# A change to a kernel

A Trainium2 kernel in raw Bass. Each change is traced through the code before it is run; then its result is given, and at the end why.

## The inputs

From the reference program:

~~~python
D_MODEL = 1024
BATCH = 1
SEQ = 512
DEPTH = 2
N_MIXERS = 2
N_RET_LAYERS = (DEPTH + 1) // 2
N_DSA_LAYERS = DEPTH // 2
D_FF = 2816
RMS_EPS = 1e-6
RET_HEADS = 4
RET_DK = D_MODEL // RET_HEADS
RET_DV = 2 * RET_DK
RET_CHUNK = 128
ROT_BASE = 10000.0
RET_IN = 2 * RET_HEADS * RET_DK + 2 * RET_HEADS * RET_DV
DSA_HEADS = 8
DSA_HEAD_DIM = D_MODEL // DSA_HEADS
DSA_Q_RANK = 256
DSA_KV_RANK = 256
IDX_HEADS = 8
IDX_DIM = 64
TOPK_MAX = 256
Q_BLOCK = 128
DSA_IN = DSA_Q_RANK + DSA_KV_RANK + IDX_DIM + IDX_HEADS
kernel_name = 'hybrid_retention_dsa_macaron'
_drawn_inputs = setup_inputs
def setup_inputs(seed: int = 0) -> dict:
    key = jax.random.key(seed)
    ks = iter(jax.random.split(key, 32))
    def w(shape, fan_in):
        return jax.random.normal(next(ks), shape, jnp.float32) * (fan_in ** -0.5)
    def gain(shape):
        return 1.0 + 0.02 * jax.random.normal(next(ks), shape, jnp.float32)
    NR, ND = N_RET_LAYERS, N_DSA_LAYERS
    return {
        'x': jax.random.normal(next(ks), (BATCH, SEQ, D_MODEL), jnp.float32),
        'norm_ffn1': gain((DEPTH, D_MODEL)),
        'w_ffn1_in': w((DEPTH, D_MODEL, 2 * D_FF), D_MODEL),
        'w_ffn1_out': w((DEPTH, D_FF, D_MODEL), D_FF),
        'norm_mix': gain((DEPTH, D_MODEL)),
        'norm_ffn2': gain((DEPTH, D_MODEL)),
        'w_ffn2_in': w((DEPTH, D_MODEL, 2 * D_FF), D_MODEL),
        'w_ffn2_out': w((DEPTH, D_FF, D_MODEL), D_FF),
        'ret_w_in': w((NR, D_MODEL, RET_IN), D_MODEL),
        'ret_w_out': w((NR, RET_HEADS * RET_DV, D_MODEL), RET_HEADS * RET_DV),
        'dsa_w_in': w((ND, D_MODEL, DSA_IN), D_MODEL),
        'dsa_q_norm': gain((ND, DSA_Q_RANK)),
        'dsa_kv_norm': gain((ND, DSA_KV_RANK)),
        'dsa_w_uq': w((ND, DSA_Q_RANK, DSA_HEADS * DSA_HEAD_DIM), DSA_Q_RANK),
        'dsa_w_qidx': w((ND, DSA_Q_RANK, IDX_HEADS * IDX_DIM), DSA_Q_RANK),
        'dsa_kidx_g': gain((ND, IDX_DIM)),
        'dsa_kidx_b': 0.02 * jax.random.normal(next(ks), (ND, IDX_DIM), jnp.float32),
        'dsa_w_uk': w((ND, DSA_KV_RANK, DSA_HEADS, DSA_HEAD_DIM), DSA_KV_RANK),
        'dsa_w_uv': w((ND, DSA_KV_RANK, DSA_HEADS, DSA_HEAD_DIM), DSA_KV_RANK),
        'dsa_w_out': w((ND, DSA_HEADS * DSA_HEAD_DIM, D_MODEL), DSA_HEADS * DSA_HEAD_DIM),
        'final_norm': gain((D_MODEL,)),
    }
def setup_inputs(seed=0):
    import zlib
    import numpy as np
    out = dict(_drawn_inputs(seed))
    spreads = {}
    factors = {'norm_ffn1': 3.043,
     'norm_ffn2': 4.071,
     'dsa_q_norm': 5.059,
     'dsa_kv_norm': 8.0,
     'dsa_kidx_g': 5.427,
     'dsa_kidx_b': 5.04,
     'final_norm': 2.95}
    for name, (base, spread) in spreads.items():
        noise = np.random.default_rng([zlib.crc32(name.encode()), seed]).standard_normal(out[name].shape)
        drawn = base * np.exp(spread * noise) if base else spread * noise
        out[name] = __import__('jax').numpy.asarray(drawn.astype(out[name].dtype))
    for name, factor in factors.items():
        out[name] = (out[name] * factor).astype(out[name].dtype)
    return out
~~~

## The kernel

This version passes the check below. Parts that the changes do not touch are left out, as marked.

~~~python
from contextlib import ExitStack
import numpy as np
import concourse.bass as bass
from concourse import mybir
P = 128
D_MODEL, SEQ, D_FF = 1024, 512, 2816
EPS = 1e-6
CHUNKS = D_MODEL // P
BLOCKS = SEQ // P
FF_TILES = D_FF // P
RET_HEADS, RET_DK, RET_DV = 4, 256, 512
ROT_BASE = 10000.0
# ... lines 13 to 22 left out
HALF_TILES = FF_TILES // 2
OUT_UNIT = HALF_TILES * P
FFN_OUT_UNITS = 2 * CHUNKS
# ... lines 26 to 33 left out
SUBLAYERS = ("ffn", "ret", "ffn", "ffn", "dsa", "ffn")
N_PRODUCTS = 7
OUT_TILES = CHUNKS // 2
OUT_STEPS = N_PRODUCTS * OUT_TILES
UNITS_OF = {"ffn": OUT_STEPS, "ret": 0, "dsa": DSA_UNITS}
FIRST_UNIT = [sum(UNITS_OF[k] for k in SUBLAYERS[:s]) for s in range(len(SUBLAYERS) + 1)]
STATS = [("norm", _s) for _s in range(len(SUBLAYERS) + 1)]
HALF_CHUNKS, HALF_SEQ = CHUNKS // 2, SEQ // 2
GROUP_TILES = 4
GROUPS = FF_TILES // GROUP_TILES
# ... lines 44 to 50 left out
TURNED = 2 + 4 * GROUPS
OUT_PRODUCTS = ("x11w11", "x12w21", "S1T1", "S2T2", "S3T3", "x22T4", "S4w22")
OUT_QUARTERS = {"x11w11": "w11", "x12w21": "w21", "S4w22": "w22"}
T_SUMS = ("S1T1", "S2T2", "S3T3", "x22T4")
T_TERMS = {"S1T1": ("w11", "w12"), "S2T2": ("S1T1", "w22"), "S3T3": ("w12", "w22"), "x22T4": ("S2T2", "w21")}
# ... lines 56 to 110 left out
def build(nc, ctx, x_in, w_ffn_in, w_ffn_out, w_ret_in, w_ret_out, w_dsa, w_dsa_idx,
          gains_in, rotary_in, decay_in, out):
    LINE = 128
    base = (nc.sbuf_base + 63) // 64 * 64
    def at(name, offset, width, dtype=FP32):
        return nc.alloc_sbuf_tensor_at(name, [P, width], dtype, offset=offset)
    def row(name, offset, widths, dtype=FP32):
        tensors = []
        for n, width in enumerate(widths):
# ... lines 120 to 132 left out
    x_at = (small_end + LINE - 1) // LINE * LINE
    chunk = 4 * SEQ
    x_res = at("x_res", x_at, CHUNKS * SEQ)
    xn_hi = at("xn_hi", x_at + CHUNKS * chunk, CHUNKS * SEQ, FP32R)
    xn_lo = at("xn_lo", x_at + 2 * CHUNKS * chunk, CHUNKS * SEQ, FP32R)
    sums_at = x_at + 3 * CHUNKS * chunk
    SUM = HALF_CHUNKS * HALF_SEQ
    s_raw = [at(f"s_raw{n}", sums_at + 8 * SUM * n + 4 * SUM, SUM) for n in range(4)]
    s_lo = [at(f"s_lo{n}", sums_at + 8 * SUM * n + 4 * SUM, SUM, FP32R) for n in range(4)]
    s_hi = [at(f"s_hi{n}", sums_at + 8 * SUM * n, SUM, FP32R) for n in range(4)]
    gated_at = sums_at + 4 * 8 * SUM
    gated_raw = at("gated_raw", gated_at, FF_TILES * SEQ)
    gated_lo = at("gated_lo", gated_at, FF_TILES * SEQ, FP32R)
    room = gated_at + FF_TILES * chunk
    quad = [at(f"quad_{name}", room + 8192 * n, UNIT) for n, name in enumerate(QUADS)]
    part_at = [room + 4 * 8192 + 8192 * n for n in (2, 3, 1, 0)]
    part_hi = [at(f"part_hi{n}", part_at[n], PART, FP32R) for n in range(4)]
    part_lo = [at(f"part_lo{n}", part_at[n] + 4 * PART, PART, FP32R) for n in range(4)]
    post = room + 8 * 8192
    p1, u2, v, p5 = [[at(f"{name}_{t}", post + 4096 * n + chunk * t, SEQ) for t in range(2)]
                      for n, name in enumerate(("p1", "u2", "v", "p5"))]
    rest_gated = at("rest_gated", post + 4096, BLOCKS * 2 * P)
    square_sum = at("square_sum", post + 16384, SEQ)
    identity = at("identity", post + 16384 + chunk, P)
    ones = at("ones", post + 16384 + chunk + 4 * P, P)
    rest_at = {0: post, 2: sums_at + 16384, 3: sums_at + 16384, 5: room}
    rest_raw = {s: at(f"rest_raw{s}", a, 2 * UNIT) for s, a in rest_at.items()}
    out_size = 4 * OUT_UNIT
    place_size = 2 * out_size
# ... lines 162 to 169 stand in the diff
                "G": sums_at + 1024, "H": sums_at + 1024 + place_size, "J": left_lo_at[1]}
    assert left_size == place_size and left_lo_at[1] + left_size <= sums_at + 1024
    out_raw = {n: at(f"out_raw_{n}", a, OUT_UNIT) for n, a in place_at.items()}
    out_lo = {n: at(f"out_lo_{n}", a, OUT_UNIT, FP32R) for n, a in place_at.items()}
    out_hi = {n: at(f"out_hi_{n}", a + out_size, OUT_UNIT, FP32R) for n, a in place_at.items()}
    first_raw = [at(f"first_raw{n}", sums_at + 1024 + out_size * n, OUT_UNIT) for n in range(OUT_TILES)]
# ... lines 176 to 181 stand in the diff
    w_lo = row("w_lo", gated_at, [UNIT] * 2, FP32R)
    dsa_out_parts = [(at(f"dsa_out_hi{n}", x_at + (1 + n) * CHUNKS * chunk, UNIT, FP32R),
                      at(f"dsa_out_lo{n}", x_at + (1 + n) * CHUNKS * chunk + 4 * UNIT, UNIT, FP32R))
                     for n in range(2)]
    first_temp = at("first_temp", gated_at, CHUNKS * SEQ)
    sum_part = at("sum_part", gated_at + 12 * chunk, HALF_CHUNKS * HALF_SEQ)
    last_diagonal = at("last_diagonal", sums_at + HALF_CHUNKS * chunk, SEQ)
# ... lines 189 to 192 left out
    top = gated_at
    def place(name, width, dtype=FP32):
        nonlocal top
        t = at(name, top, width, dtype)
        top += (4 * width + 31) // 32 * 32
# ... lines 198 to 254 left out
    k_idx_hi, k_idx_lo = ([nc.alloc_sbuf_tensor_at(f"{name}{n}", [P, SEQ], FP32R, offset=k_at[i + n])
                           for n in range(2)] for name, i in (("k_idx_hi", 0), ("k_idx_lo", 2)))
    idx_copy = place("idx_copy", SEQ)
    dsa_square = place("dsa_square", SEQ)
    dsa_diagonal = place("dsa_diagonal", SEQ)
    assert top <= post + 16384
    squares_at = {"ffn": at("ffn_square", post + 3 * chunk, SEQ),
# ... lines 262 to 268 stand in the diff
    gains_loaded, rotary_loaded = sem("gains_loaded"), sem("rotary_loaded")
    x_squared = sem("x_squared")
    decay_loaded = sem("decay_loaded")
    raw_loaded = [sem(f"raw_loaded{n}") for n in range(2)] + [sem("uq_loaded")]
    w_hi_made, w_lo_made = sem("w_hi_made"), sem("w_lo_made")
    unit_done = sem("unit_done")
    half_done = sem("half_done")
    x_updated = sem("x_updated")
# ... lines 277 to 285 left out
    x_added = sem("x_added")
# ... lines 287 to 325 left out
    out_loaded = {place: sem(f"out_loaded_{place}") for place in sorted(set(OUT_PLACES))}
# ... lines 327 to 336 left out
    v_made, up1_made, up2_made = sem("v_made"), sem("up1_made"), sem("up2_made")
    gate1_summed, gate1_made, gate2_summed, gate2_made = (
        sem("gate1_summed"), sem("gate1_made"), sem("gate2_summed"), sem("gate2_made"))
    gated1_made, gated2_made = sem("gated1_made"), sem("gated2_made")
    gated_turned, gated_stored = sem("gated_turned"), sem("gated_stored")
# ... lines 342 to 374 left out
    def cols(t, i, width=SEQ):
        return t[:, bass.ts(i, width)]
    def tile(t, i):
        return t[:, i * P:(i + 1) * P]
# ... lines 379 to 402 left out
    def quarter_pair(f, quarter, dt):
        half, columns = {"w11": (0, 0), "w12": (0, 1), "w21": (1, 0), "w22": (1, 1)}[quarter]
        first = f * FFN_OUT_UNITS + 2 * (OUT_TILES * columns + dt)
        return w_ffn_out[first:first + 4].rearrange("(d h) p c -> p d h c", h=2)[:, :, half]
    def t_pair(f, name, dt):
        first = (f * len(T_SUMS) + T_SUMS.index(name)) * OUT_TILES + dt
# ... lines 409 to 422 left out
    def left_tiles(t, p, j):
        a, b = LEFT_BATCHES[p][j]
        return t[:, :].rearrange("p (n t) -> p n t", n=HALF_TILES)[:, a:b]
    def gated_tiles(t, half, tokens, a=0, b=HALF_TILES):
        tiles = t[:, :].rearrange("p (n t) -> p n t", n=FF_TILES)
        return tiles[:, HALF_TILES * half + a:HALF_TILES * half + b, HALF_SEQ * tokens:HALF_SEQ * (tokens + 1)]
    def left_raw(p, j):
        name = OUT_PRODUCTS[p]
        if name in ("S1T1", "S2T2"):
            return left_tiles(left_sum, p, j)
        half, tokens = {"x11w11": (0, 0), "x12w21": (1, 0), "S3T3": (0, 0), "x22T4": (1, 1), "S4w22": (1, 0)}[name]
        return gated_tiles(gated_raw, half, tokens, *LEFT_BATCHES[p][j])
    def left_low_of(p, j):
        name = OUT_PRODUCTS[p]
        if name in ("x11w11", "x12w21", "S1T1", "S2T2"):
# ... lines 438 to 460 stand in the diff
        return len(X_ADDS) * ffn_of(s) + x_adds(s).index(name) + 1
    def ffn_of(s):
        return SUBLAYERS[:s].count("ffn")
    def unit_loads(u):
        s = stage_of(u)
        n = u - FIRST_UNIT[s]
        before = sum(UNITS_OF[k] for k in SUBLAYERS[:s] if k != "ffn")
# ... lines 468 to 471 left out
    def w_space_free(engine, u):
        s = stage_of(u)
        n = u - FIRST_UNIT[s]
        if SUBLAYERS[s] != "ffn" and n < 2:
            engine.wait_ge(unit_done, FIRST_UNIT[s] - 2 * OUT_TILES)
# ... lines 477 to 554 left out
    def _(sp):
# ... lines 556 to 559 left out
        def load_first(u, source):
            sp.wait_ge(unit_done, FIRST_UNIT[stage_of(u)] - 2 * OUT_TILES)
# ... lines 562 to 570 left out
        def load_quad(s, g, n):
            f = ffn_of(s)
            at = {"w11": 0, "w21": 1, "w12": 2, "w22": 3}[QUADS[n]] * HALF_CHUNKS * P
            first = f * FF_TILES + GROUP_TILES * g
            source = w_ffn_in[first:first + GROUP_TILES].rearrange("u p c -> p u c")
            sp.dma_start(in_four(quad[n]), source[:, :, at:at + HALF_CHUNKS * P]).then_inc(quad_loaded[n], 16)
        for s, kind in enumerate(SUBLAYERS):
            u0, g0 = FIRST_UNIT[s], groups_before(s)
            if kind == "ffn":
# ... lines 580 to 583 left out
                elif SUBLAYERS[s - 1] == "ffn":
                    sp.wait_ge(unit_done, u0 - 2 * OUT_TILES)
                elif SUBLAYERS[s - 1] == "ret":
                    sp.wait_ge(ret_part_used, ret_product(RET_HEADS - 1, "S4w22"))
# ... lines 588 to 603 left out
                for g in range(GROUPS):
                    if g > 0:
                        sp.wait_ge(sums_made, 8 * (g0 + g))
                    load_quad(s, g, 0)
                    if g > 0:
                        sp.wait_ge(part_lo_made, parts + part_of(g - 1, PRODUCTS.index("S3T3"), 1) + 1)
                    load_quad(s, g, 1)
                    if g > 0:
                        sp.wait_ge(part_lo_made, parts + part_of(g - 1, PRODUCTS.index("S4w22"), 1) + 1)
                    load_quad(s, g, 2)
                    if g > 0:
                        sp.wait_ge(part_lo_made, parts + part_of(g - 1, PRODUCTS.index("x22T4"), 1) + 1)
# ... lines 616 to 618 left out
                for i in range(OUT_TILES):
                    last_in = "S2T2" if i < 2 else "S3T3"
                    sp.wait_ge(part_used, parts_through(f, GROUPS - 1, PRODUCTS.index(last_in)))
                    load_out_unit(i)
                for i in range(OUT_TILES, OUT_STEPS):
                    name, dt, before = out_name(i), i % OUT_TILES, out_before(i)
                    if OUT_PLACES[i] == "J":
                        sp.wait_ge(unit_done, u0 + out_count("S2T2") + OUT_TILES)
                    elif OUT_PLACES[i] == "F" and before is None:
                        sp.wait_ge(unit_done, u0 + out_count("S1T1") + OUT_TILES)
                    elif OUT_PLACES[i] in "GH" and before is None:
                        sp.wait_ge(w_lo_made, u0 + (2 if OUT_PLACES[i] == "G" else 4))
                    elif before is None:
                        sp.wait_ge(part_used, parts_through(f, GROUPS - 1, PRODUCTS.index("x22T4")))
# ... lines 633 to 637 left out
            elif kind == "ret":
                sp.wait_ge(unit_done, u0 - 2 * OUT_TILES)
# ... lines 640 to 726 left out
    def _(pool):
# ... lines 728 to 734 left out
        def sum_norm_squares(s, chunk_ready, square):
            before = squares_before(("norm", s))
            nc.gpsimd.memset(square_sum[:, :], 0.0).then_inc(squares_done, 1)
            def chunk(k):
# ... lines 739 to 751 left out
        for s, kind in enumerate(SUBLAYERS):
# ... lines 753 to 825 left out
            if kind == "ffn":
                f = ffn_of(s)
                def t_copy(name, dt):
                    first = T_TERMS[name][0]
# ... lines 830 to 837 left out
                def quads_in(g):
                    pool.wait_ge(quad_loaded[3], 16 * (GROUPS * f + g + 1))
# ... lines 840 to 862 left out
            sum_norm_squares(s + 1, lambda k: pool.wait_ge(x_updated, k + (CHUNKS * s + 1)), squares_at[kind])
        inverse_rms(("norm", len(SUBLAYERS)), r_col)
    @block.scalar
    def _(act):
        copy = ACT.Copy
        def split_unit(u, pair=0):
# ... lines 869 to 878 left out
            nc.scalar.activation(hi[:, :size], raw[:, :size], copy).then_inc(w_hi_made, 1)
        def split_part(f, h, source, ready=None):
# ... lines 881 to 884 left out
            nc.scalar.activation(in_four(part_hi[part_slot(h)]), source, copy).then_inc(part_hi_made, 1)
# ... lines 886 to 892 left out
        def split_ret(kind, h, i):
            n = ret_part(kind, h, i)
            source, of = ret_source(kind, h, i)
            if 2 <= n < 6:
                act.wait_ge(unit_done, FIRST_UNIT[SUBLAYERS.index("ret")] - (1 if n < 4 else 0))
# ... lines 898 to 901 left out
            elif kind == "g" and "T" in PRODUCTS[i // 2]:
                before = 2 * ("S1T1", "S2T2", "S3T3", "x22T4").index(PRODUCTS[i // 2])
                act.wait_ge(sums_made, 8 * (g0 + h) + before + i % 2 + 1)
            else:
                act.wait_ge(ret_quad_loaded[of], ret_load_count(of, (kind, h)))
            nc.scalar.activation(ret_part_bufs(kind, h, i)[0], source, copy).then_inc(ret_hi_made, 1)
# ... lines 908 to 910 left out
        def copy_broadcast(which, to):
            act.wait_ge(broadcast_done, broadcast_count(which))
            nc.scalar.activation(to[:, :], bank[STAT_BANK][:, :], copy).then_inc(r_ready, 1)
        def residual(s, d):
            act.wait_ge(x_updated, CHUNKS * s + 1 + d)
            stream_hi(s + 1, d)
        def scaled_copy(s, k):
            nc.scalar.activation(cols(ret_sum_part, k, HALF_SEQ), cols(x_res, HALF_CHUNKS + k)[:, HALF_SEQ:],
                                 copy, scale=gain(s, HALF_CHUNKS + k)).then_inc(x22_scaled, 1)
# ... lines 920 to 932 left out
        for s, kind in enumerate(SUBLAYERS):
            u0 = FIRST_UNIT[s]
            g0, m = groups_before(s), sums_before(s)
            last = s == len(SUBLAYERS) - 1
            if kind == "ffn":
# ... lines 938 to 943 left out
                for k in range(HALF_CHUNKS):
                    nc.scalar.activation(cols(sum_part, k, HALF_SEQ), cols(x_res, HALF_CHUNKS + k)[:, HALF_SEQ:],
                                         copy, scale=gain(s, HALF_CHUNKS + k)).then_inc(x22_scaled, 1)
# ... lines 947 to 953 left out
                def sum_hi(n):
                    nc.scalar.activation(s_hi[n][:, :], s_raw[n][:, :], copy).then_inc(s_hi_made, 1)
                def group_part(g, i, half):
                    n = {"x11w11": 0, "S1T1": 0, "S2T2": 0, "x12w21": 3, "S3T3": 1, "S4w22": 2, "x22T4": 3}
                    name = PRODUCTS[i]
                    if "T" in name:
                        before = 2 * ("S1T1", "S2T2", "S3T3", "x22T4").index(name)
                        ready = sums_made, sums0 + 8 * g + before + half + 1
                    else:
                        ready = quad_loaded[n[name]], 16 * (GROUPS * f + g + 1)
# ... lines 964 to 967 left out
                def copy_product(g, i, to, copied):
                    act.wait_ge(part_used, parts_through(f, g, i))
                    for t in range(2):
                        nc.scalar.activation(to[t][:, :], bank[(0, 4)[i] + t][:, :], copy).then_inc(copied, 1)
                def store_turned(g, half):
                    for n in range(2):
                        act.wait_ge(gated_turned, turned0 + 2 + 4 * g + 2 * half + n + 1)
# ... lines 975 to 981 stand in the diff
                        act.wait_ge(gated_turned, turned0 + n + 1)
                        nc.scalar.activation(cols(gated_raw, REST[n]), bank[6 + n][:, :], copy)\
                            .then_inc(gated_stored, 1)
                def rest_gate():
                    act.wait_ge(part_used, parts_through(f, 0, -1))
                    act.wait_ge(r_col_done, stat_count(("norm", s)))
                    for t in range(BLOCKS):
                        both = bank[(6, 7, 2, 3)[t]][:, :].rearrange("p (n a c) -> p n a c", n=2, a=2)
                        nc.scalar.activation(rest_of(t), both[:, :, 0, :], ACT.Silu, scale=r_col[:, t:t + 1])\
                            .then_inc(rest_gate_made, 1)
                def gate_1(g):
                    act.wait_ge(part_used, parts_through(f, g, PRODUCTS.index("x12w21")))
                    for t in range(2):
                        act.wait_ge(u2_made, 2 * (g0 + g) + t + 1)
                        nc.scalar.activation(p1[t][:, :], bank[t][:, :], ACT.Silu, scale=r_col[:, t:t + 1])\
                            .then_inc(gate1_made, 1)
                def gate_2(g):
                    for t in range(2):
                        act.wait_ge(gate2_summed, 2 * (g0 + g) + t + 1)
                        nc.scalar.activation(u2[t][:, :], u2[t][:, :], ACT.Silu, scale=r_col[:, 2 + t:3 + t])\
                            .then_inc(gate2_made, 1)
                def out_high(i):
                    if OUT_PLACES[i] == "A" and out_before(i) is None:
                        act.wait_ge(part_used, parts_through(f, GROUPS - 1, PRODUCTS.index("S4w22")))
                    elif OUT_PLACES[i] == "I":
                        act.wait_ge(part_used, parts_through(f, GROUPS - 1, PRODUCTS.index("S4w22")))
                        act.wait_ge(part_lo_made, parts_through(f, GROUPS - 1, PRODUCTS.index("x22T4")))
                    elif i < OUT_TILES:
                        act.wait_ge(part_used, parts_through(f, GROUPS - 1, PRODUCTS.index("x22T4")))
                        act.wait_ge(gated1_made, 2 * GROUPS * (f + 1))
                    act.wait_ge(out_loaded[OUT_PLACES[i]], loads_count(f, i))
                    raw, hi, _ = out_bufs(i)
                    nc.scalar.activation(hi[:, :], raw[:, :], copy).then_inc(w_hi_made, 1)
                def left_high(p, j):
                    name = OUT_PRODUCTS[p]
                    if name == "x11w11":
                        act.wait_ge(sums_made, sums0 + 8 * GROUPS)
                        act.wait_ge(part_lo_made, parts_through(f, GROUPS - 1, PRODUCTS.index("S3T3")))
                        if j > 0:
                            act.wait_ge(part_lo_made, parts_through(f, GROUPS - 1, PRODUCTS.index("S4w22")))
                        act.wait_ge(gated_stored, turned0 + 2 + 4 * 3)
                    elif name == "x12w21":
                        act.wait_ge(unit_done, u0 + OUT_PLACES.index("I") + 1)
                        act.wait_ge(gated_stored, turned0 + TURNED - 2)
                    else:
                        act.wait_ge(unit_done, u0 + out_count(OUT_PRODUCTS[p - 2]) + OUT_TILES)
# ... lines 1028 to 1031 left out
                def square(k):
                    done = squares_before(("norm", s + 1))
                    act.wait_ge(x_updated, CHUNKS * s + 1 + k)
# ... lines 1035 to 1053 left out
                for g in range(GROUPS):
# ... lines 1055 to 1068 left out
                    if g > 0:
                        act.wait_ge(gated1_made, 2 * (GROUPS * f + g))
# ... lines 1071 to 1159 left out
            elif kind == "ret":
                def sum_hi(n, made):
                    act.wait_ge(s_made, 13 * m + made)
                    raw = ret_s2 if n == 1 else s_raw[n]
                    nc.scalar.activation(s_hi[n][:, :], raw[:, :], copy).then_inc(s_hi_made, 1)
# ... lines 1165 to 1382 left out
    def _(dve):
# ... lines 1384 to 1388 left out
        def link(instruction):
            dve.wait_ge(vector_step, count_step(instruction))
# ... lines 1391 to 1443 left out
        def first_s2(s, k):
            dve.wait_ge(s_made, 13 * sums_before(s) + k + 1)
            nc.vector.scalar_tensor_tensor(
                cols(ret_s2, k, HALF_SEQ), cols(x_res, k)[:, :HALF_SEQ],
                minus_gains[:, bass.ds(s * CHUNKS + k, 1)],
                cols(s_raw[0], k, HALF_SEQ), ALU.mult, ALU.add).then_inc(s_made, 1)
# ... lines 1450 to 1459 left out
        for s, kind in enumerate(SUBLAYERS):
            u0 = FIRST_UNIT[s]
            g0, m = groups_before(s), sums_before(s)
# ... lines 1463 to 1466 left out
            if kind == "ffn":
# ... lines 1468 to 1479 left out
                def make_s2():
                    for k in range(HALF_CHUNKS):
                        dve.wait_ge(s_made, 13 * m + k + 1)
                        nc.vector.scalar_tensor_tensor(
                            cols(s_raw[1], k, HALF_SEQ), cols(x_res, k)[:, :HALF_SEQ], minus_gain(k),
                            cols(s_raw[0], k, HALF_SEQ), ALU.mult, ALU.add).then_inc(s_made, 1)
# ... lines 1486 to 1513 left out
                def add_quads(g, to, other, after, summed=None, halves=range(2)):
                    dve.wait_ge(quad_loaded[to], 16 * (GROUPS * f + g + 1))
                    dve.wait_ge(quad_loaded[other], 16 * (GROUPS * f + g + 1))
                    for half in halves:
                        if after is not None:
                            dve.wait_ge(part_lo_made, PARTS * f + part_of(g, after, half) + 1)
                        if summed is not None:
                            dve.wait_ge(sums_made, 8 * (g0 + g) + 2 * summed + half + 1)
                        nc.vector.tensor_tensor(quad_half(to, half), quad_half(to, half),
                                                quad_half(other, half), ALU.add).then_inc(sums_made, 1)
                def rest_gated_tiles():
                    for t in range(BLOCKS):
                        both = bank[(6, 7, 2, 3)[t]][:, :].rearrange("p (n a c) -> p n a c", n=2, a=2)
# ... lines 1527 to 1530 left out
                def make_u2(g):
                    count = 2 * (g0 + g)
                    dve.wait_ge(part_used, parts_through(f, g, PRODUCTS.index("S2T2")))
                    if g == 0:
                        dve.wait_ge(gated_turned, TURNED * f + 2)
                    else:
                        dve.wait_ge(gated2_made, 2 * (GROUPS * f + g))
# ... lines 1538 to 1541 left out
                def make_u3(g):
                    count = 2 * (g0 + g)
                    dve.wait_ge(part_used, parts_through(f, g, PRODUCTS.index("S3T3")))
# ... lines 1545 to 1548 left out
                def make_v(g):
                    count = 2 * (g0 + g)
                    dve.wait_ge(gated_turned, TURNED * f + 2 + 4 * g)
# ... lines 1552 to 1561 left out
                def up_1(g):
                    count = 2 * (g0 + g)
                    dve.wait_ge(part_used, parts_through(f, g, PRODUCTS.index("S4w22")))
                    for t in range(2):
                        dve.wait_ge(v_made, count + t + 1)
                        nc.vector.tensor_tensor(v[t][:, :], bank[4 + t][:, :], v[t][:, :], ALU.add)\
                            .then_inc(up1_made, 1)
                def sum_gate_2(g):
                    count = 2 * (g0 + g)
                    dve.wait_ge(part_used, parts_through(f, g, PRODUCTS.index("x22T4")))
                    for t in range(2):
                        dve.wait_ge(up2_made, count + t + 1)
                        nc.vector.tensor_tensor(u2[t][:, :], bank[2 + t][:, :], u2[t][:, :], ALU.add)\
                            .then_inc(gate2_summed, 1)
                def gated_1(g):
                    count = 2 * (g0 + g)
                    for t in range(2):
                        dve.wait_ge(up1_made, count + t + 1)
# ... lines 1580 to 1600 left out
                def sum_left(name):
                    x11, x12 = gated_tiles(gated_raw, 0, 0), gated_tiles(gated_raw, 1, 0)
                    x21, x22 = gated_tiles(gated_raw, 0, 1), gated_tiles(gated_raw, 1, 1)
                    total = left_sum[:, :].rearrange("p (n t) -> p n t", n=HALF_TILES)
                    to, a, b, op = {"S1": (total, x21, x22, ALU.subtract), "S2": (total, total, x11, ALU.subtract),
                                    "S3": (x11, x11, x21, ALU.subtract), "S4": (x12, x12, total, ALU.add)}[name]
                    if name == "S1":
                        dve.wait_ge(gated_stored, TURNED * (f + 1))
                    elif name == "S2":
                        dve.wait_ge(left_lo_made, left_count(f, OUT_PRODUCTS.index("S1T1"), 1))
# ... lines 1611 to 1613 left out
                def add_square(k):
                    done = squares_before(("norm", s + 1))
                    dve.wait_ge(chunk_squared, CHUNKS * f + k + 1)
                    first = chunk_square[0]
                    if k > 1:
                        dve.wait_ge(squares_done, done + k - 1)
                        first = square_sum
                    nc.vector.tensor_tensor(square_sum[:, :], first[:, :], chunk_square[k % 2][:, :], ALU.add)\
# ... lines 1622 to 1635 stand in the diff
                        done.then_inc(x_added, 1)
                if s > 0 and not after_ffn:
                    rest(s, 1)
                make_s1()
# ... lines 1640 to 1735 left out
                dve.wait_ge(x_added, x_added_count(s, "x11 P1 a"))
# ... lines 1737 to 1739 left out
                dve.wait_ge(x_added, x_added_count(s, "x11 P1 b"))
# ... lines 1741 to 1764 left out
                dve.wait_ge(x_added, x_added_count(s, "x22 P5 0"))
# ... lines 1766 to 1768 left out
                dve.wait_ge(x_added, x_added_count(s, f"x22 P5 {pieces(s, 'Z')[-1][0]}"))
# ... lines 1770 to 1788 left out
                dve.wait_ge(x_added, x_added_count(s, "x12 P6 b"))
# ... lines 1790 to 1830 left out
            elif kind == "ret":
# ... lines 1832 to 1857 left out
                def rotate(h, kind):
                    to, first = ((q_rot, 4), (k_rot, 2))["qk".index(kind)]
# ... lines 1860 to 1894 left out
                def decay_scores(h):
                    dve.wait_ge(decay_loaded, 16 * (h + 1))
                    for j in (0, 1, 3, 2):
                        width = SEQ - P * j
# ... lines 1899 to 1914 left out
                def add_product(h, name, ready, to, result, other=None):
                    first = {"S2T2": 2, "x12w21": 0, "S3T3": 2, "S4w22": 4, "x22T4": 2}[name]
# ... lines 1917 to 2057 left out
            else:
# ... lines 2059 to 2132 left out
                for c in range(IDX_HEADS):
# ... lines 2134 to 2139 left out
                    else:
                        dve.wait_ge(weighted, c)
                        nc.vector.scalar_tensor_tensor(scores_of(b), part, head_w, scores_of(b),
                                                       ALU.mult, ALU.add).then_inc(weighted, 1)
# ... lines 2144 to 2193 left out
                def early_update(d):
                    dve.wait_ge(early_out_done, d + 1)
                    to = cols(x_res, d)[:, :HALF_SEQ]
                    nc.vector.tensor_tensor(to, early_out(), to, ALU.add).then_inc(early_updated, 1)
                def late_update(d):
                    to = cols(x_res, d)[:, HALF_SEQ:]
                    nc.vector.tensor_tensor(to, late_out(d), to, ALU.add).then_inc(x_updated, 1)
# ... lines 2201 to 2250 left out
    def _(pe):
        mm = nc.tensor.matmul
        def product(to, slot, at, hi, lo, start, stop, width=P, of=None):
# ... lines 2254 to 2257 left out
        def product_of_parts(to, hi, lo, slot, kk, start, stop, joins=False):
# ... lines 2259 to 2266 left out
        def from_stream(to, slot, first_tile, ready=None):
# ... lines 2268 to 2273 left out
        def sum_over_features(which):
            pe.wait_ge(squares_done, squares_before(which) + square_ops(which))
            for b in range(BLOCKS):
                done = mm(bank[stat_bank(which)][:, b:b + 1], tile(square_sum, b), ones[:, :1], start=True,
                          stop=True)
            done.then_inc(stat_done, 1)
        def broadcast(which):
            pe.wait_ge(diagonal_done, broadcast_count(which))
            mm(bank[STAT_BANK][:, :], ones[:, :], ret_diagonal[:, :], start=True, stop=True)\
                .then_inc(broadcast_done, 1)
        pe.wait_ge(consts_made, 4)
        for n in range(14):
            mm(bank[STAT_BANK][:, :P], identity[:, :], ones[:, :], start=True, stop=True)
        for s, kind in enumerate(SUBLAYERS):
# ... lines 2288 to 2293 stand in the diff
                for h in range(REST_PARTS):
                    pe.wait_ge(part_lo_made, parts0 + h + 1)
                    for kk in range(2):
                        k = 2 * h + kk
# ... lines 2298 to 2305 left out
                def left(name, k, t):
# ... lines 2307 to 2309 left out
                    k, t = {"x11": (k, t), "x12": (HALF_CHUNKS + k, t), "x22": (HALF_CHUNKS + k, 2 + t)}[name[:3]]
                    return tile(xn_hi, k * BLOCKS + t), tile(xn_lo, k * BLOCKS + t)
                def group_product(g, i):
                    name = PRODUCTS[i]
                    to = {"x11w11": 0, "x12w21": 0, "S2T2": 2, "S3T3": 2, "x22T4": 2, "S1T1": 4, "S4w22": 4}[name]
                    for half in range(2):
                        h = part_of(g, i, half)
                        pe.wait_ge(part_lo_made, parts0 + h + 1)
                        for kk in range(2):
                            k = 2 * half + kk
                            if name == "S3T3" and g == 0:
                                pe.wait_ge(s_lo_made, 7 * m + (2 if s == 0 else 3) + k + 1)
                            for t in range(2):
                                hi, lo = left(name, k, t)
                                joins = name == "x12w21"
                                done = product_of_parts(bank[to + t][:, :], hi, lo, part_slot(h), kk,
                                                        k == 0 and not joins, k == HALF_CHUNKS - 1, joins)
# ... lines 2327 to 2330 left out
                        for t in range(BLOCKS):
                            done = nc.tensor.transpose(tile(bank[6 + n], t), tile(rest_gated, 2 * t + n),
                                                       identity[:, :])
                        done.then_inc(gated_turned, 1)
# ... lines 2335 to 2345 stand in the diff
                    count = 2 * (g0 + g)
                    if g > 0:
                        pe.wait_ge(gate1_made, count)
                    group_product(g, 0)
                    if g > 0:
                        turn(g - 1, 0)
                    if g > 0:
                        pe.wait_ge(up1_made, count)
# ... lines 2354 to 2357 left out
                    if g > 0:
                        turn(g - 1, 1)
                        pe.wait_ge(gate2_summed, count)
# ... lines 2361 to 2368 left out
                    pe.wait_ge(p5_copied, count + 2)
                    group_product(g, 5)
                    pe.wait_ge(u3_made, count + 2)
                    group_product(g, 6)
# ... lines 2373 to 2386 stand in the diff
                        pe.wait_ge(x_added, x_added_count(s, f"x12 P6 {ab}"))
                    elif name == "x22T4":
                        pe.wait_ge(x_added, x_added_count(s, f"x22 P7 {ab}"))
# ... lines 2390 to 2409 stand in the diff
                    out_step(i)
                    if i in (0, 2):
                        turn(GROUPS - 1, i // 2)
            elif kind == "ret":
                def project(h, kind):
                    first = (4, 2)["qk".index(kind)]
                    for i in range(2):
# ... lines 2417 to 2419 left out
                        for k in range(CHUNKS):
                            if n == 0:
                                pe.wait_ge(xn_lo_made, CHUNKS * s + k + 1)
                            done = product(bank[first + i][:, :], None, k * P, cols(xn_hi, k), cols(xn_lo, k),
# ... lines 2424 to 2484 left out
                def head_out(h, d):
# ... lines 2486 to 2489 left out
                    if d >= 4 and h == RET_HEADS - 1:
                        pe.wait_ge(x_updated, CHUNKS * s + d - 3)
# ... lines 2492 to 2499 left out
                for h in range(RET_HEADS):
                    if h > 0:
                        pe.wait_ge(up1_made, 2 * (g0 + h))
# ... lines 2503 to 2524 left out
                    pe.wait_ge(p1_copied, 2 * (g0 + h) + 2)
                    group_product(h, 3)
                    pe.wait_ge(u2_made, 2 * (g0 + h) + 2)
                    group_product(h, 4)
                    pe.wait_ge(p5_copied, 2 * (g0 + h) + 2)
                    group_product(h, 5)
                    pe.wait_ge(u3_made, 2 * (g0 + h) + 2)
# ... lines 2532 to 2534 left out
                pe.wait_ge(up1_made, 2 * (g0 + RET_HEADS))
                for d in range(CHUNKS):
                    if d == 2:
                        pe.wait_ge(gate2_summed, 2 * (g0 + RET_HEADS))
# ... lines 2539 to 2761 left out
        for at in (0, qk):
# ... lines 2763 to 2810 left out
~~~

## The check

Each version is built for the chip and then run in the instruction-level simulator with its race detector on. The run must end, and the outputs must be finite and agree with the reference within bounds. A version can fail by a data race, a semaphore race, a deadlock, NaN or inf, wrong values, a read of memory that it has not written, or a refusal by the build. The simulator fills memory that was never written with NaN and refuses most reads of bytes that still belong to an earlier tile. The race detector takes semaphore waits and drains, with what follows from them, as order. Queue order serves between TensorE's matmuls and transposes, except in the row-tile case below; on another engine it does not order a compute instruction's write after an earlier compute instruction's read, whatever the distance. It also counts as data races, when nothing orders them, two engines on one PSUM bank and 32-partition quadrant, reads included; two matmuls from different row tiles of one tiling mode into one bank and quadrant; and two Pool instructions in which different Q7 cores both read or both write the same 16 partitions, the cores being counted from each operand's start partition. A wait on an engine's compute instruction covers its earlier compute instructions. Most reads of SBUF or PSUM bytes last written under another tensor's name are refused, padding included.

## Change 1, to the kernel above

~~~diff
--- before.py
+++ after.py
@@ -162,8 +162,8 @@
     stream_at = x_at + CHUNKS * chunk
     left_size = 4 * HALF_TILES * HALF_SEQ
     left_lo_at = (room + left_size, stream_at + 2 * place_size)
-    left_hi = [at(f"left_hi{n}", a, HALF_TILES * HALF_SEQ, FP32R)
-               for n, a in enumerate((room, room + 2 * left_size))]
+    left_hi_at = (room, room + 2 * left_size)
+    left_hi = [at(f"left_hi{n}", a, HALF_TILES * HALF_SEQ, FP32R) for n, a in enumerate(left_hi_at)]
     left_lo = [at(f"left_lo{n}", a, HALF_TILES * HALF_SEQ, FP32R) for n, a in enumerate(left_lo_at)]
     place_at = {"A": room + 3 * left_size, "B": room + 4 * left_size, "C": room + 5 * left_size,
                 "D": stream_at, "E": stream_at + place_size, "F": left_lo_at[0], "I": room + 2 * left_size,
@@ -176,6 +176,8 @@
     assert sums_at + 1024 + OUT_TILES * out_size <= gated_at
     left_sum_at = place_at["C"] + place_size
     left_sum = at("left_sum", left_sum_at, HALF_TILES * HALF_SEQ)
+    arena_width = (left_sum_at - x_at) // 4
+    left_arena = at("left_arena", x_at, arena_width, FP32R)
     assert left_sum_at + left_size <= post + 16384
     w_raw = row("w_raw", sums_at, [UNIT] * 2)
     w_hi = row("w_hi", sums_at + 2 * 4 * UNIT, [UNIT] * 2, FP32R)
@@ -262,7 +264,8 @@
                   "ret": ret_square, "dsa": dsa_square}
     chunk_square = [at(f"chunk_square{n}", post + chunk * (2 + n), SEQ) for n in range(2)]
     t_sums = nc.dram_tensor("t_sums", (SUBLAYERS.count("ffn") * len(T_SUMS) * OUT_TILES, P, OUT_UNIT), FP32).ap()
-    bank = [ctx.enter_context(nc.psum_tensor(f"bank{n}", [P, SEQ], FP32)) for n in range(8)]
+    banks = ctx.enter_context(nc.psum_tensor("banks", [P, 8 * SEQ], FP32))
+    bank = [banks[:, SEQ * n:SEQ * (n + 1)] for n in range(8)]
     def sem(name):
         return ctx.enter_context(nc.semaphore(name))
     x_loaded = [sem(f"x_loaded{n}") for n in range(CHUNKS)]
@@ -438,23 +441,30 @@
             return left_tiles(left_lo[p % 2], p, j)
         half, tokens = {"S3T3": (0, 0), "x22T4": (1, 1), "S4w22": (1, 0)}[name]
         return gated_tiles(gated_lo, half, tokens, *LEFT_BATCHES[p][j])
-    def left_low_tile(p, k):
+    def left_low_at(p, k):
         name = OUT_PRODUCTS[p]
         if name in ("x11w11", "x12w21", "S1T1", "S2T2"):
-            return cols(left_lo[p % 2], k, HALF_SEQ)
+            return left_lo_at[p % 2] + 4 * HALF_SEQ * k
         half, tokens = {"S3T3": (0, 0), "x22T4": (1, 1), "S4w22": (1, 0)}[name]
-        return cols(gated_lo, HALF_TILES * half + k)[:, HALF_SEQ * tokens:HALF_SEQ * (tokens + 1)]
+        return gated_at + chunk * (HALF_TILES * half + k) + 4 * HALF_SEQ * tokens
+    def left_parts(p, k):
+        both = sorted([left_hi_at[p % 2] + 4 * HALF_SEQ * k, left_low_at(p, k)])
+        return bass.AP(left_arena, (both[0] - x_at) // 4,
+                       [[arena_width, P], [(both[1] - both[0]) // 4, 2], [1, HALF_SEQ]])
+    def left_low_tile(p, k):
+        return bass.AP(left_arena, (left_low_at(p, k) - x_at) // 4, [[arena_width, P], [1, HALF_SEQ]])
+    def one_width(s, chain, dt):
+        return chain == "Z" and s == len(SUBLAYERS) - 1 and dt == OUT_TILES - 1
     def chain_of(p):
         return {"x12w21": "V", "S1T1": "Z", "S4w22": "Z"}.get(OUT_PRODUCTS[p], "Y")
     def pieces(s, chain):
         return [(0, 2), (2, 3), (3, 4)] if chain == "Z" and s == len(SUBLAYERS) - 1 else [(0, 2), (2, 4)]
+    def upper_banks(s):
+        return (4, 5, 6, 7) if s + 1 < len(SUBLAYERS) and SUBLAYERS[s + 1] == "ret" else (6, 7, 4, 5)
     def out_bank(s, chain, dt):
-        if chain == "Z" and s == len(SUBLAYERS) - 1 and dt == OUT_TILES - 1:
-            return 6, 0
-        first = {"Y": 0, "V": 2, "Z": 4}[chain]
-        if s + 1 < len(SUBLAYERS) and SUBLAYERS[s + 1] == "ret":
-            first = {"Y": 0, "V": 4, "Z": 2}[chain]
-        return first + dt // 2, dt % 2
+        return dt if chain == "Y" else upper_banks(s)[dt]
+    def turned_bank(s, g, half, n):
+        return 6 + n if g < GROUPS - 1 else upper_banks(s)[2 * half + n]
     def x_adds(s):
         return [n for n in X_ADDS if "P5" not in n][:4] + [f"x22 P5 {a}" for a, _ in pieces(s, "Z")] + X_ADDS[6:]
     def x_added_count(s, name):
@@ -975,7 +985,8 @@
                         to = gated_raw[:, :].rearrange("p (n t) -> p n t", n=FF_TILES)
                         first = GROUP_TILES * g + 2 * n
                         nc.scalar.activation(to[:, first:first + 2, HALF_SEQ * half:HALF_SEQ * (half + 1)],
-                                             bank[6 + n][:, :].rearrange("p (n t) -> p n t", n=2), copy)\
+                                             bank[turned_bank(s, g, half, n)].rearrange("p (n t) -> p n t", n=2),
+                                             copy)\
                             .then_inc(gated_stored, 1)
                 def store_rest():
                     for n in range(2):
@@ -1622,14 +1633,17 @@
                         .then_inc(squares_done, 1)
                 def add_out(name, p, piece, part, factor):
                     (a, b), chain = piece, chain_of(p)
-                    n, first = out_bank(s, chain, a)
+                    n = out_bank(s, chain, a)
                     columns, tokens = {"x11": (0, 0), "x12": (1, 0), "x21": (0, 1), "x22": (1, 1)}[name]
                     x = x_res[:, :].rearrange("p (k t) -> p k t", k=CHUNKS)
                     to = x[:, OUT_TILES * columns + a:OUT_TILES * columns + b,
                            HALF_SEQ * tokens:HALF_SEQ * (tokens + 1)]
-                    made = bank[n][:, :].rearrange("p (d t) -> p d t", d=2)[:, first:first + b - a]
+                    made = banks[:, SEQ * n:SEQ * (n + b - a)].rearrange("p (d i t) -> p d i t", d=b - a, i=2)
                     dve.wait_ge(unit_done, u0 + OUT_TILES * p + b)
-                    done = nc.vector.scalar_tensor_tensor(to, made, factor, to, ALU.mult, ALU.add)
+                    done = nc.vector.scalar_tensor_tensor(to, made[:, :, 0], factor, to, ALU.mult, ALU.add)
+                    if not one_width(s, chain, a):
+                        link(done)
+                        done = nc.vector.scalar_tensor_tensor(to, made[:, :, 1], factor, to, ALU.mult, ALU.add)
                     if part is None:
                         done.then_inc(x_updated, b - a)
                     else:
@@ -2288,6 +2302,8 @@
             u0 = FIRST_UNIT[s]
             g0, m = groups_before(s), sums_before(s)
             norm = ("norm", s)
+            if s > 0 and SUBLAYERS[s - 1] == "ffn":
+                pe.wait_ge(x_updated, CHUNKS * (s - 1) + OUT_TILES + 2)
             if kind == "ffn":
                 f = ffn_of(s)
                 parts0 = PARTS * f
@@ -2335,11 +2351,13 @@
                 def turn(g, half):
                     from_, made = ((v, gated1_made), (p5, gated2_made))[half]
                     pe.wait_ge(made, 2 * (GROUPS * f + g + 1))
+                    if g == GROUPS - 1:
+                        pe.wait_ge(up1_made, 2 * (g0 + GROUPS))
                     for n in range(2):
                         pe.wait_ge(gated_stored, TURNED * f + 4 * g + 2 * half + n + 1)
                         for m in range(2):
                             for t in range(2):
-                                done = nc.tensor.transpose(tile(bank[6 + n], 2 * m + t),
+                                done = nc.tensor.transpose(tile(bank[turned_bank(s, g, half, n)], 2 * m + t),
                                                            tile(from_[t], 2 * n + m), identity[:, :])
                         done.then_inc(gated_turned, 1)
                 for g in range(GROUPS):
@@ -2373,14 +2391,19 @@
                 def out_step(i):
                     p, dt = i // OUT_TILES, i % OUT_TILES
                     name, chain = OUT_PRODUCTS[p], chain_of(p)
-                    n, first = out_bank(s, chain, dt)
                     piece = next(q for q in pieces(s, chain) if q[0] <= dt < q[1])
                     ab = "ab"[dt // 2]
-                    if name == "x11w11":
+                    if name == "x11w11" and dt == 0:
                         pe.wait_ge(gate1_made, 2 * (g0 + GROUPS))
+                    elif name == "x11w11" and dt == 2:
+                        pe.wait_ge(gate2_summed, 2 * (g0 + GROUPS))
                     elif name == "x12w21" and dt == 0:
                         pe.wait_ge(up1_made, 2 * (g0 + GROUPS))
-                        pe.wait_ge(gate2_summed, 2 * (g0 + GROUPS))
+                        pe.wait_ge(gated_stored, TURNED * (f + 1) - 2)
+                    elif name == "x12w21" and dt == 2:
+                        pe.wait_ge(gated_stored, TURNED * (f + 1))
+                    elif name == "S1T1":
+                        pe.wait_ge(x_added, x_added_count(s, f"x11 P2 {ab}"))
                     elif name == "S2T2":
                         pe.wait_ge(x_added, x_added_count(s, f"x11 P1 {ab}"))
                     elif name == "S3T3":
@@ -2390,20 +2413,24 @@
                     elif name == "S4w22":
                         pe.wait_ge(x_added, x_added_count(s, f"x22 P5 {piece[0]}"))
                     pe.wait_ge(w_lo_made, u0 + i + 1)
-                    to = cols(bank[n], first, HALF_SEQ)
-                    opens = name in ("x11w11", "x12w21", "S1T1") and dt == piece[0]
-                    closes = dt == piece[1] - 1
-                    joins = name in ("S2T2", "S3T3", "x22T4", "S4w22")
+                    both = bank[out_bank(s, chain, dt)]
+                    to = cols(both, 0, HALF_SEQ)
+                    opens = name in ("x11w11", "x12w21", "S1T1")
+                    joins = not opens
                     _, hi, lo = out_bufs(i)
                     batches = [a for a, _ in LEFT_BATCHES[p]]
                     for k in range(HALF_TILES):
                         if dt == 0 and k in batches:
                             pe.wait_ge(left_lo_made, left_count(f, p, batches.index(k)))
-                        left_hi_k, left_lo_k = cols(left_hi[p % 2], k, HALF_SEQ), left_low_tile(p, k)
-                        first_in, last_in = opens and k == 0, closes and k == HALF_TILES - 1
+                        left_hi_k = cols(left_hi[p % 2], k, HALF_SEQ)
+                        first_in, last_in = opens and k == 0, k == HALF_TILES - 1
                         w_hi_k, w_lo_k = hi[:, k * P:(k + 1) * P], lo[:, k * P:(k + 1) * P]
-                        mm(to, w_hi_k, left_hi_k, start=first_in, stop=False, skip_group_check=joins)
-                        mm(to, w_hi_k, left_lo_k, start=False, stop=False, skip_group_check=joins)
+                        if one_width(s, chain, dt):
+                            mm(to, w_hi_k, left_hi_k, start=first_in, stop=False, skip_group_check=joins)
+                            mm(to, w_hi_k, left_low_tile(p, k), start=False, stop=False, skip_group_check=joins)
+                        else:
+                            mm(both.rearrange("p (n t) -> p n t", n=2), w_hi_k, left_parts(p, k),
+                               start=first_in, stop=False, skip_group_check=joins)
                         done = mm(to, w_lo_k, left_hi_k, start=False, stop=last_in, skip_group_check=joins)
                     done.then_inc(unit_done, 1)
                 for i in range(OUT_STEPS):
~~~

### Trace

1. Hunks in order.
   - `left_hi_at` names the two offsets of `left_hi`.
   - `left_arena` is a new FP32R SBUF tensor from `x_at` to `left_sum_at`.
   - `banks` replaces eight PSUM tensors, and `bank[n]` becomes a view of it.
   - `left_low_at`, `left_parts` and `left_low_tile` address the left operands through `left_arena`. `out_bank` now gives one bank per `dt`, and `turned_bank` and `upper_banks` move the last group's transposes.
   - `store_turned` reads `turned_bank`.
   - `add_out` adds two half banks with a `link` between.
   - The PE gains a wait on `x_updated` at each sublayer that follows an ffn.
   - `turn` waits on `up1_made` for the last group.
   - `out_step` gets new waits, and one 512-column matmul replaces two of 256 columns.

2. Offsets of the arena. `chunk` is 2048, so `stream_at` = x_at+16384 and `sums_at` = x_at+49152. SUM is 1024, so `gated_at` = x_at+81920 and `room` = x_at+126976. `left_size` = 4·11·256 = 11264 and `place_size` = 8·1408 = 11264. `left_hi_at` = (x_at+126976, x_at+149504), and `left_lo_at` = (x_at+138240, x_at+38912). `left_sum_at` = room+67584 = x_at+194560, so `arena_width` = 48640. Every left operand lies inside the arena, which adds no space because it aliases bytes already allocated.

3. Does the middle step of `left_parts` fit its field? For p=0 it is 11264/4 = 2816 elements. For p=1 it is (149504−38912)/4 = 27648, the same for every k. For p=4 at k=0 the low part is at gated_at and the high part at room, which gives 45056/4 = 11264, smaller at later k. For p=5 the low part starts at gated_at+2048·11+1024 = gated_at+23552 and the high part at gated_at+67584, which gives 11008. The SBUF page of the Trainium skill says 32768 elements overflow the 16-bit step, and 27648 is below that. Dim 0 steps `arena_width`, exactly one row, and the later step stays inside the row. The shape and the encoding are legal.

4. Is the arithmetic right when `sorted` swaps the two parts? For p=1 the low part comes first. The half banks then hold w_hi·lo and w_hi·hi, and `mm(to, w_lo_k, left_hi_k...)` adds w_lo·hi to the first half. `add_out` adds both halves, so the sum is the three-term product in either order. The output is 2·256 = 512 fp32, which is one bank. `first_in` is true only at k=0 of an opening product, and that wide matmul covers both halves.

5. The last ffn, dt=3 of chain Z, uses `one_width`: two matmuls of 256 columns, and `add_out` reads only `made[:, :, 0]`. Its piece is (3,4), so `one_width(s, chain, a)` sees a=3 and agrees. For Z piece (0,2) the banks are 6,7 and for (2,3) bank 4. The slice `SEQ * n:SEQ * (n + b - a)` takes contiguous banks in both upper orders.

6. The two DVE instructions in `add_out` write and then read `to`. `link(done)` puts a wait on `vector_step` between them, and the outward increment sits on the second. The only PSUM tensor input of each is `made`. Legal and ordered.

7. PSUM reuse, s=0 (next is ret): `upper_banks` is 4,5,6,7. `turn(4, 0)` writes banks 4,5 after `up1_made` reaches its final count, when `up_1` has read them. `turn(4, 1)` writes banks 6,7 after `gated_stored` reaches 19 and 20 of the 22. Group 3's last stores gave 17 and 18, so those banks are free. For s=2 the halves go to 6,7 and then 4,5, under the same waits.

8. Opening of V: dt=0 waits for `TURNED * (f + 1) - 2`, the stores of the first half, and dt=2 waits for all 22. In both orders dt 0,1 use the first half's banks and dt 2,3 the second's. Z opens after `x11 P2 a` or `b`, the printed wait for V's reader. Y takes banks 0 to 3: dt=0 waits `gate1_made`, dt=2 waits `gate2_summed`, after which `sum_gate_2` has read banks 2,3. The transposes at i=0 and i=2 come before V, so these waits make no visible cycle.

9. The PE wait `CHUNKS * (s - 1) + OUT_TILES + 2` is 6 of the 8 updates of the previous ffn. The DVE makes these from `unit_done` of products already issued, so it can be met. Two updates may remain, on the last two upper banks. In a following ffn, S1T1 takes banks 4,5, and its left sums need the updated chunks in their second token half only. Most of the lines for the other kinds are left out.

10. Who writes the bytes that the matmuls now read? Before, the moving operands were `left_hi_k` = `cols(left_hi[p % 2], k, HALF_SEQ)` and `cols(left_lo[p % 2], ...)` or `cols(gated_lo, ...)`: the names under which the split writes them. `left_low_of` still returns `left_tiles(left_lo[p % 2], p, j)` or `gated_tiles(gated_lo, ...)`. The diff moves no writer to `left_arena`; that name appears only in its allocation and in the two `bass.AP(left_arena, ...)` operands.

11. First trip: s=0, p=0, i=0, k=0. The PE waits for `left_lo_made`, so the bytes at room and room+11264 are complete. `left_parts(0, 0)` then gives `bass.AP(left_arena, 126976/4, [[48640, P], [2816, 2], [1, 256]])`. The bytes at room were last written as `left_hi0`, and those at room+11264 as `left_lo0`. The check refuses most reads of bytes last written under another tensor's name. The semaphore orders the access in time but does not change the name. Equal offset and dtype do not change it either.

12. Is the same aliasing harmless elsewhere in the printed code? `gated_raw` and `gated_lo` share an address, but `left_low_of` supplies `gated_lo` as the name for the low parts, and the old `left_low_tile` read that name. `s_raw` and `s_lo` are likewise two names for one place. Those pairs therefore do not show that a cross-name read is allowed. `banks` has no such fault, since every `bank[n]` is a view of the one PSUM tensor.

13. Weighing. Arithmetic, step width, bank order and the new waits hold on the printed lines. The reads through `left_arena` happen on every schedule, first at the opening output product of the first ffn. The forecast is a refused read in the simulator at that matmul. What uncertainty remains is whether the ownership test is applied to this hand-made alias.

Verdict before the run: it reads memory that it has not written, or goes out of bounds (chance of passing: 24 in 100).

### Result

The version read memory that it had not written, or went out of bounds.

~~~text
RuntimeError: Attempt to read data for sbuf tensor left_arena_141 (id: 98) accessed memory that's potentially conflicting with
  - left_hi0_102 (line 116, 
~~~

## Trying a fix

Steps 10 and 11 found this fault: `left_arena_141` (id 98) reads bytes last written as `left_hi0_102`, allocated at line 116; the message is cut there. Writer names must match, so `left_hi`, `left_lo` and `gated_lo` become arena views, which covers every output product's operands.

~~~diff
--- before.py
+++ after.py
@@ -143,5 +143,4 @@
     gated_at = sums_at + 4 * 8 * SUM
     gated_raw = at("gated_raw", gated_at, FF_TILES * SEQ)
-    gated_lo = at("gated_lo", gated_at, FF_TILES * SEQ, FP32R)
     room = gated_at + FF_TILES * chunk
     quad = [at(f"quad_{name}", room + 8192 * n, UNIT) for n, name in enumerate(QUADS)]
@@ -164,6 +163,4 @@
     left_lo_at = (room + left_size, stream_at + 2 * place_size)
     left_hi_at = (room, room + 2 * left_size)
-    left_hi = [at(f"left_hi{n}", a, HALF_TILES * HALF_SEQ, FP32R) for n, a in enumerate(left_hi_at)]
-    left_lo = [at(f"left_lo{n}", a, HALF_TILES * HALF_SEQ, FP32R) for n, a in enumerate(left_lo_at)]
     place_at = {"A": room + 3 * left_size, "B": room + 4 * left_size, "C": room + 5 * left_size,
                 "D": stream_at, "E": stream_at + place_size, "F": left_lo_at[0], "I": room + 2 * left_size,
@@ -179,4 +176,10 @@
     arena_width = (left_sum_at - x_at) // 4
     left_arena = at("left_arena", x_at, arena_width, FP32R)
+    def in_arena(offset, width):
+        first = (offset - x_at) // 4
+        return left_arena[:, first:first + width]
+    left_hi = [in_arena(a, HALF_TILES * HALF_SEQ) for a in left_hi_at]
+    left_lo = [in_arena(a, HALF_TILES * HALF_SEQ) for a in left_lo_at]
+    gated_lo = in_arena(gated_at, FF_TILES * SEQ)
     assert left_sum_at + left_size <= post + 16384
     w_raw = row("w_raw", sums_at, [UNIT] * 2)
~~~

Writers and readers of the left operands now share the name `left_arena`, with unchanged addresses, dtype and waits, and no bytes are added. Slices of a view already work for `bank`. The risks are a left-out line that needs a tensor handle, a left-out writer with its own name, an ownership test that spans the gap between the two parts, and a PSUM group fault hidden until now. On balance a pass is somewhat likelier than not. Chance of passing: 68 in 100.

The patched version was refused by the build.

~~~text
DOES NOT COMPILE: (TensorTensor: I-4669)Source Kernel "kernel:"File "kernel.py",line 1612 [INTERNAL_ERROR] [NCC_IBIR228] State buffer allocation failed: total size of tensors that need to be allocated in state buffer to execute I-4669 exceeds state buffer per-partition capacity.
Total accessed bytes per partition: 239624
Tensor details:
gated_raw_72: 45056 Bytes per Partition and total of: 5767168 Bytes in SB
left_arena_136: 194560 Bytes per Partition and total of: 24903680 Bytes in SB
left_arena_136: 194560 Bytes per Partition and total of: 24903680 Bytes in SB
SB partition size: 229376
[cut]
~~~

### A second try, on top of the first

The run never reached the simulator, so the first cause is neither confirmed nor refuted; its patch fell short at the build. I-4669, a TensorTensor at line 1612, touches `gated_raw_72` and, twice, `left_arena_136`. The build counts whole tensors per instruction, each once: 45056 + 194560 = 239616, and 8 more gives the printed 239624, above 229376. The split's low step likely is that instruction, and its high step likely meets the same sum. The first patch made the split write through the arena that the change had sized from `x_at` to `left_sum_at`. The operands need only x_at+38912, which is `left_lo_at[1]`, to `left_hi_at[1] + left_size`, x_at+160768: 121856 bytes. Shrinking the arena mends every such instruction; making `gated_raw` a view would force FP32R on raw data. The message's tail is cut.

~~~diff
--- before.py
+++ after.py
@@ -174,8 +174,9 @@
     left_sum_at = place_at["C"] + place_size
     left_sum = at("left_sum", left_sum_at, HALF_TILES * HALF_SEQ)
-    arena_width = (left_sum_at - x_at) // 4
-    left_arena = at("left_arena", x_at, arena_width, FP32R)
+    arena_at = left_lo_at[1]
+    arena_width = (left_hi_at[1] + left_size - arena_at) // 4
+    left_arena = at("left_arena", arena_at, arena_width, FP32R)
     def in_arena(offset, width):
-        first = (offset - x_at) // 4
+        first = (offset - arena_at) // 4
         return left_arena[:, first:first + width]
     left_hi = [in_arena(a, HALF_TILES * HALF_SEQ) for a in left_hi_at]
@@ -453,8 +454,8 @@
     def left_parts(p, k):
         both = sorted([left_hi_at[p % 2] + 4 * HALF_SEQ * k, left_low_at(p, k)])
-        return bass.AP(left_arena, (both[0] - x_at) // 4,
+        return bass.AP(left_arena, (both[0] - arena_at) // 4,
                        [[arena_width, P], [(both[1] - both[0]) // 4, 2], [1, HALF_SEQ]])
     def left_low_tile(p, k):
-        return bass.AP(left_arena, (left_low_at(p, k) - x_at) // 4, [[arena_width, P], [1, HALF_SEQ]])
+        return bass.AP(left_arena, (left_low_at(p, k) - arena_at) // 4, [[arena_width, P], [1, HALF_SEQ]])
     def one_width(s, chain, dt):
         return chain == "Z" and s == len(SUBLAYERS) - 1 and dt == OUT_TILES - 1
~~~

The counted total for such an instruction falls to 121856 + 45056 = 166912 bytes, plus the 8, below 229376; a third tensor such as `left_sum` also fits. Every view stays inside the 30464-element row: the p=1 step of 27648 plus 2816 ends exactly at it. Addresses do not move. The simulator's ownership test on the two-part read, the PSUM group state and the new bank order are still unrun, so some risk remains. Chance of passing: 74 in 100.

The patched version passed the check.

The run confirms that the smaller arena satisfies the build and that the simulator accepts the two-part reads; the patched version was not run on a chip. Addresses, values and waits are those of change 1, so the renaming only quiets the ownership check. Nothing of the change is given up but the wider arena. "The split's low step likely is that instruction", and its high step, were guesses at left-out lines; no run tested either alone.

## Why change 1 failed

The rule that decides the case stands in the check: most reads of bytes last written under another tensor's name are refused. Before change 1 the products read through `left_hi`, `left_lo` and `gated_lo` themselves, the names of the writers.

The first try met a second rule, the build's: the whole tensors that one instruction touches must together fit one SBUF partition, however few of their elements it uses. Change 1 alone kept within it, since only matmuls used the arena: 194560 bytes and 5632 for a weight part make 200192. Once the split wrote through the arena beside `gated_raw`, the total was too large.

No byte or order is altered, so only the checker objected to the alias. The SBUF page of the Trainium skill makes an operand one start address and steps, with no name; a chip would read the stored values (not run).

The trace in hindsight. The trace's forecast was right. Steps 10 and 11 decided it and hold. Step 10's claim about the split writing `left_hi` rested on left-out lines; the message bears it out. Step 9's closing, "its left sums need the updated chunks", also rested on left-out lines. The result settles step 13's doubt whether the ownership test covers the hand-made alias: it does. Step 2's remark that the arena adds no space holds for the layout, but the first try showed that its full width still counts in each instruction that names it. The patched version leaves the middle steps, the bank order and the new waits of steps 3 to 9 alone; only the row step `arena_width` shrinks, to 30464, still one row.

To carry over. When a change reads existing SBUF bytes through a new overlapping tensor, here so that one access pattern can span two buffers, check that the last write of those bytes before each such read goes under the new tensor's name too; earlier writes may use another name. Equal addresses, dtype and semaphore order do not satisfy this check. Check too that the new tensor fits one partition together with the other SBUF tensors of each instruction that names it: the build counts its whole width there.
